# A change to a kernel

A Trainium2 kernel in Tile. Each change is traced through the code before it is run; then its result is given, and at the end why.

## The inputs

From the reference program:

~~~python
D_MODEL = 2048
BATCH = 1
SEQ = 512
DEPTH = 2
DEC_BATCH = 8
DEC_SEQ = 16
PAST_LEN = 512
CHUNK = 64
Q_BLOCK = 128
N_MIXERS = 2
N_SB_LAYERS = (DEPTH + 1) // 2
N_GLA_LAYERS = DEPTH // 2
SB_HEADS = 16
SB_HEAD_DIM = D_MODEL // SB_HEADS
SB_WIDTH = SB_HEADS * SB_HEAD_DIM
GLA_HEADS = 4
GLA_DK = (D_MODEL // 2) // GLA_HEADS
GLA_DV = D_MODEL // GLA_HEADS
GLA_GATE_RANK = 16
GLA_TAU = 16.0
GLA_IN = 2 * GLA_HEADS * GLA_DK + 2 * GLA_HEADS * GLA_DV + GLA_GATE_RANK
EPS = 1e-6
kernel_name = "sb_gla_hybrid_stream_step"
_drawn_inputs = setup_inputs
def setup_inputs(seed: int = 0) -> dict:
    key = jax.random.key(seed)
    ks = jax.random.split(key, 18)
    nrm = lambda k, shape, s: jax.random.normal(k, shape, jnp.float32) * s
    D = D_MODEL
    return {
        "x_prompt": nrm(ks[0], (BATCH, SEQ, D), 1.0),
        "x_sample": nrm(ks[1], (DEC_BATCH, DEC_SEQ, D), 1.0),
        "cache_sb_k": nrm(ks[2], (N_SB_LAYERS, DEC_BATCH, PAST_LEN, SB_HEADS, SB_HEAD_DIM), 1.0),
        "cache_sb_v": nrm(ks[3], (N_SB_LAYERS, DEC_BATCH, PAST_LEN, SB_HEADS, SB_HEAD_DIM), 1.0),
        "state_gla": nrm(ks[4], (N_GLA_LAYERS, DEC_BATCH, GLA_HEADS, GLA_DK, GLA_DV), 1.0),
        "c_prompt": nrm(ks[5], (BATCH, D), 1.0),
        "c_sample": nrm(ks[6], (DEC_BATCH, D), 1.0),
        "w_ada": nrm(ks[7], (DEPTH, D, 3 * D), 0.5 * D ** -0.5),
        "b_ada": nrm(ks[8], (DEPTH, 3 * D), 0.01),
        "norm_g": 1.0 + nrm(ks[9], (DEPTH, D), 0.01),
        "sb_w_in": nrm(ks[10], (N_SB_LAYERS, D, 4 * SB_WIDTH), D ** -0.5),
        "sb_w_out": nrm(ks[11], (N_SB_LAYERS, SB_WIDTH, D), SB_WIDTH ** -0.5),
        "gla_w_in": nrm(ks[12], (N_GLA_LAYERS, D, GLA_IN), D ** -0.5),
        "gla_w_a2": nrm(ks[13], (N_GLA_LAYERS, GLA_GATE_RANK, GLA_HEADS * GLA_DK), GLA_GATE_RANK ** -0.5),
        "gla_b_a": nrm(ks[14], (N_GLA_LAYERS, GLA_HEADS * GLA_DK), 0.1),
        "gla_norm_g": 1.0 + nrm(ks[15], (N_GLA_LAYERS, GLA_HEADS * GLA_DV), 0.01),
        "gla_w_out": nrm(ks[16], (N_GLA_LAYERS, GLA_HEADS * GLA_DV, D), (GLA_HEADS * GLA_DV) ** -0.5),
        "final_norm_g": 1.0 + nrm(ks[17], (D,), 0.01),
    }
def setup_inputs(seed=0):
    import zlib
    import numpy as np
    out = dict(_drawn_inputs(seed))
    spreads = {}
    factors = {'norm_g': 4.673, 'gla_norm_g': 51.159, 'final_norm_g': 31.798, 'gla_b_a': 3.318}
    for name, (base, spread) in spreads.items():
        noise = np.random.default_rng([zlib.crc32(name.encode()), seed]).standard_normal(out[name].shape)
        drawn = base * np.exp(spread * noise) if base else spread * noise
        out[name] = __import__('jax').numpy.asarray(drawn.astype(out[name].dtype))
    for name, factor in factors.items():
        out[name] = (out[name] * factor).astype(out[name].dtype)
    return out
~~~

## The kernel

This version passes the check below. Parts that the changes do not touch are left out, as marked.

~~~python
from contextlib import ExitStack
import concourse.bass as bass
import concourse.tile as tile
from concourse import mybir
from concourse.masks import make_identity
from concourse._compat import with_exitstack
F32 = mybir.dt.float32
F32R = mybir.dt.float32r
U32 = mybir.dt.uint32
BF16 = mybir.dt.bfloat16
AF = mybir.ActivationFunctionType
ALU = mybir.AluOpType
P = 128
D = 2048
KT = D // P
NP = 512
NB = 8
NT = 16
T = NP + NB * NT
NSEQ = NB + 1
HALF = T // 2
PAST = 512
HEADS = 16
GH = 4
NK = 1024
EPS = 1e-6
NEG = -1.0e30
ZSCALE = 128 ** -0.5
TOK = T // P
WR = 4
NKEEP = 5
@with_exitstack
def hybrid_step_kernel(ctx: ExitStack, tc: tile.TileContext, A: dict, O: list):
    nc = tc.nc
    PS = bass.MemoryType.PSUM
    y_p, y_s, kp_o, vp_o, ks_o, vs_o, sp_o, ss_o = O
    mm = nc.tensor.matmul
    act = nc.scalar.activation
    dve = nc.vector
    def load(out, in_):
        nc.sync.dma_start(out=out, in_=in_)
    def store(out, in_):
        nc.sync.dma_start(out=out, in_=in_)
    cp = ctx.enter_context(tc.tile_pool(name="cp", bufs=1))
    hp = ctx.enter_context(tc.tile_pool(name="hp", bufs=1))
    wp = ctx.enter_context(tc.tile_pool(name="wp", bufs=3))
    ps = ctx.enter_context(tc.tile_pool(name="ps", bufs=1, space=PS))
    dp = ctx.enter_context(tc.tile_pool(name="dp", bufs=1, space=bass.MemoryType.DRAM))
    def bank(tag):
        bufs = {"mm": 5, "z": 1, "tp": 2}[tag]
        return ps.tile([P, 512], F32, tag=tag, name=f"ps_{tag}", bufs=bufs)
    ident = cp.tile([P, P], F32, name="ident")
    make_identity(nc, ident)
    mask_p = cp.tile([P, P], F32, name="mask_p")
    nc.gpsimd.memset(mask_p, 0.0)
    nc.gpsimd.affine_select(out=mask_p, in_=mask_p, pattern=[[-1, P]], base=0,
                            channel_multiplier=1, compare_op=ALU.is_gt, fill=NEG)
    mask_n = cp.tile([P, 32], F32, name="mask_n")
# ... lines 59 to 69 left out
    zero_c = cp.tile([P, 1], F32, name="zero_c")
    nc.gpsimd.memset(zero_c, 0.0)
    mhalf = cp.tile([P, TOK], F32, name="mhalf")
    nc.gpsimd.memset(mhalf, -0.5)
    crow = cp.tile([120, P], F32, name="crow")
    load(crow[0:32, :], A["norm_g"].rearrange("l (k d) -> (l k) d", d=P))
    load(crow[32:48, :], A["gla_norm_g"].rearrange("l (k d) -> (l k) d", d=P))
    load(crow[48:56, :], A["gla_b_a"].rearrange("l (k d) -> (l k) d", d=P))
    load(crow[56:120, :], A["b_ada"][:, :2 * D].rearrange("l (k d) -> l k d", d=P))
    cols = cp.tile([P, 120], F32, name="cols")
    sh_t = [cp.tile([P, KT, NSEQ], F32, name=f"sh{i}") for i in range(2)]
    sc_t = [cp.tile([P, KT, NSEQ], F32, name=f"sc{i}") for i in range(2)]
    gate_d = [dp.tile([NSEQ, D], F32, name=f"gate{i}") for i in range(2)]
    hs = [slice(0, HALF), slice(HALF, T)]
    st_d = {n: [[dp.tile([P, w], F32, name=f"{n}_{h}_{d}") for d in range(2)] for h in range(GH)]
            for n, w in (("k", 256), ("v", 512))}
    x1_d = [dp.tile([P, D], F32, name=f"x1_{a}") for a in range(TOK)]
    og_d = [[dp.tile([P, T], F32, name=f"og{l}_{k}") for k in range(KT)] for l in range(2)]
    def wpiece(src, a, n, pool=wp, bufs=2):
        r = wp.tile([P, 1024], F32, tag="wr", name="wr", bufs=WR)[:, :a * n]
        h, lo = (pool.tile([P, 1024], F32R, tag=t, name=t, bufs=bufs)[:, :a * n] for t in ("wh", "wl"))
        load(r.rearrange("p (a n) -> p a n", a=a), src)
        nc.scalar.copy(h, r)
        dve.tensor_tensor(lo, r, h.bitcast(F32), op=ALU.subtract)
        v = "p (a n) -> p a n"
        return h.rearrange(v, a=a), lo.rearrange(v, a=a)
    def ada_mod(pool, wpool, wtag, wbufs, i, k0, n):
        w, each = 64 * n, 4 // n
        acc = bank("mm")
        src = A["w_ada"][i].rearrange("(p kt) (t n) -> p kt t n", kt=KT, t=3)
        for kt in range(0, KT, each):
            r = wpool.tile([P, 1024], F32, tag=wtag, name=wtag, bufs=wbufs)
            for e in range(each):
                load(r[:, 4 * w * e:4 * w * e + 4 * w].rearrange("p (t n) -> p t n", t=2),
                     src[:, kt + e, 0:2, P * k0:P * k0 + 2 * w])
            r4 = r.rearrange("p (e q c) -> p e q c", e=each, q=4)
            for e in range(each):
                for q in range(4):
                    mm(acc[32 * q:32 * q + 32, :w], cT[:, kt + e, :], r4[:, e, q, :],
                       start=kt + e == 0, stop=kt + e == KT - 1)
            if kt + each < KT:
                yield
        row = pool.tile([P, 256], F32, tag="ada_r", name="ada_r", bufs=2)[:, :w]
        dve.tensor_copy(row, acc[:, :w])
        tp = bank("tp")
        ns = n // 2
        for s in range(ns):
            nc.tensor.transpose(tp[:, P * s:P * s + P], row[:, P * s:P * s + P], ident)
        v = tp[:, :P * ns].rearrange("p (s t h r) -> p t h s r", s=ns, t=2, h=2)
        for h in range(2):
            ks = slice(k0 + ns * h, k0 + ns * h + ns)
            def col(c0):
                return cols[:, c0 + ks.start:c0 + ks.stop].unsqueeze(2).to_broadcast([P, ns, NSEQ])
            sh, sc, b0 = sh_t[i][:, ks, :], sc_t[i][:, ks, :], 56 + 32 * i
            dve.tensor_tensor(sh, v[:, 0, h, :, :NSEQ], col(b0), op=ALU.add)
            dve.scalar_tensor_tensor(sc, v[:, 1, h, :, :NSEQ], 1.0, col(b0 + KT), op0=ALU.add, op1=ALU.add)
            dve.tensor_tensor(sc, sc, col(16 * i), op=ALU.mult)
        yield
    def ada_gate(pool, i):
        bias = pool.tile([P, 512], F32, tag="ada_bg", name="ada_bg")
# ... lines 130 to 134 left out
        for kt in range(KT):
            for hf in range(2):
                r = wp.tile([P, 1024], F32, tag="wr", name="wr", bufs=WR)
# ... lines 138 to 150 left out
    def rstd_of(pool, ss, n, name):
        w = ss.shape[1]
        ms = pool.tile([P, w], F32, tag=name + "_ms", name=name + "_ms")
        nc.gpsimd.tensor_scalar(ms, ss, 1.0 / n, EPS, op0=ALU.mult, op1=ALU.add)
        r = pool.tile([P, w], F32, tag=name + "_r", name=name + "_r")
        nc.gpsimd.tensor_tensor(r, ms, mhalf[:, :w], op=ALU.pow)
        return r
    def rstd_row(pool, ss, bc, a):
        r = rstd_of(pool, ss, D, "nrm")
        wide = pool.tile([P, P], F32, tag="rstd_w", name="rstd_w", bufs=2)
        dve.tensor_copy(wide, r.to_broadcast([P, P]))
        tp = bank("tp")
        mm(tp[:, :P], wide, ident, start=True, stop=True)
        nc.scalar.copy(bc[:, P * a:P * a + P], tp[:, :P])
    def modulate(pool, i, kt, xT, bc):
        h = hp.tile([P, T], F32R, tag=f"hh{kt}", name=f"hh{kt}")
        t = pool.tile([P, T], F32, tag="mod", name="mod", bufs=3)
# ... lines 168 to 174 left out
        lo = hp.tile([P, T], F32R, tag=f"hl{kt}", name=f"hl{kt}")
        act(h[:, :NP], t[:, :NP], AF.Identity, bias=b0)
        nc.scalar.copy(h[:, NP:], t[:, NP:])
        dve.scalar_tensor_tensor(lo[:, :NP], t[:, :NP], b0, h[:, :NP].bitcast(F32),
                                 op0=ALU.add, op1=ALU.subtract)
        dve.tensor_tensor(lo[:, NP:], t[:, NP:], h[:, NP:].bitcast(F32), op=ALU.subtract)
        return h, lo
    def x_src(a):
        if a < 4:
            return A["x_prompt"][0, P * a:P * a + P, :]
        return A["x_sample"].rearrange("b t d -> (b t) d")
    FULL = [(4 * n, 4) for n in range(4)]
    fill, rate = iter(()), 1
    def more():
        for _ in range(rate):
            next(fill, None)
    def ws_gemm(hT, w, n0, evac, segs=FULL):
        acc = [[bank("mm") for _ in hs] for _ in range(2)]
        src = w.rearrange("(kt p) n -> p kt n", p=P)
        k_first, k_last = segs[0][0], segs[-1][0] + segs[-1][1] - 1
        for k0, nk in segs:
            wh, wl = wpiece(src[:, k0:k0 + nk, n0:n0 + 256], nk, 256)
            for half in range(2):
                c = slice(P * half, P * half + P)
                for k4 in range(nk):
                    kt = k0 + k4
                    h, lo = hT[kt]
                    for l, r, last in ((wh, h, False), (wh, lo, False), (wl, h, True)):
                        for nt, s in enumerate(hs):
                            mm(acc[half][nt][:, :HALF], l[:, k4, c], r[:, s],
                               start=kt == k_first and l is wh and r is h,
                               stop=kt == k_last and last)
                if k0 == segs[-1][0]:
                    for nt in range(2):
                        evac(half, nt, acc[half][nt][:, :HALF])
            more()
    def hs_gemm256(hT, w, n0, evac, segs=FULL):
        acc = [bank("mm") for _ in range(3)]
        src = w.rearrange("(kt p) n -> p kt n", p=P)
        k_first, k_last = segs[0][0], segs[-1][0] + segs[-1][1] - 1
        for k0, nk in segs:
            wh, wl = wpiece(src[:, k0:k0 + nk, n0:n0 + 256], nk, 256)
            for g in range(3):
                for a in range(2 * g, min(2 * g + 2, TOK)):
                    o = acc[g][:, 256 * (a % 2):256 * (a % 2) + 256]
                    c = slice(P * a, P * a + P)
                    for k4 in range(nk):
                        kt = k0 + k4
                        h, lo = hT[kt]
                        for l, r, first, last in ((h, wh, True, False), (h, wl, False, False), (lo, wh, False, True)):
                            mm(o, l[:, c], r[:, k4, :], start=kt == k_first and first and a % 2 == 0,
                               stop=kt == k_last and last, skip_group_check=True)
                if k0 == segs[-1][0]:
                    for a in range(2 * g, min(2 * g + 2, TOK)):
                        evac(a, acc[g][:, 256 * (a % 2):256 * (a % 2) + 256])
            more()
    def hs_gemm512(hT, w, n0, evac, mid=None, toks=range(TOK), piece=wpiece):
        acc = {a: bank("mm") for a in toks}
        src = w.rearrange("(kt p) n -> p kt n", p=P)
        for pc in range(8):
            if pc == 2 and mid is not None:
                mid()
            for k2 in range(2):
                hT[2 * pc + k2]
            wh, wl = piece(src[:, 2 * pc:2 * pc + 2, n0:n0 + 512], 2, 512)
            for a in toks:
                c = slice(P * a, P * a + P)
                for k2 in range(2):
                    kt = 2 * pc + k2
                    h, lo = hT[kt]
                    for l, r, first, last in ((h, wh, True, False), (h, wl, False, False), (lo, wh, False, True)):
                        mm(acc[a], l[:, c], r[:, k2, :], start=kt == 0 and first, stop=kt == KT - 1 and last)
                if pc == 7:
                    evac(a, acc[a])
            more()
    class Branch(dict):
        def __init__(self, layer):
            self.layer, self.on_chip = layer, {}
        def __missing__(self, kt):
            r = self.on_chip.get(kt)
            if r is None:
                r = wp.tile([P, 1024], F32, tag="wr", name="og_in", bufs=WR)[:, :T]
                load(r, og_d[self.layer][kt])
            h = hp.tile([P, T], F32R, tag=f"hh{kt}", name=f"hh{kt}")
            lo = hp.tile([P, T], F32R, tag=f"hl{kt}", name=f"hl{kt}")
            nc.scalar.copy(h, r)
            dve.tensor_tensor(lo, r, h.bitcast(F32), op=ALU.subtract)
            self[kt] = h, lo
            return self[kt]
    def abreast(units, n):
        going = []
        while units or going:
            while units and len(going) < n:
                going.append(units.pop(0))
            going = [u for u in going if next(u, u) is not u]
    def gate_bc(pool, i, c):
        g = pool.tile([P, 2, 512], F32, tag="gate_bc", name="gate_bc", bufs=2)
        cs = slice(512 * c, 512 * c + 512)
        load(g[:, 0, :], gate_d[i][0, cs].partition_broadcast(P))
        for b in range(NB):
            load(g[NT * b:NT * b + NT, 1, :], gate_d[i][1 + b, cs].partition_broadcast(NT))
        return g
    l0 = ExitStack()
    ad = l0.enter_context(tc.tile_pool(name="ad", bufs=1, reuse_waits="tile"))
    qp = l0.enter_context(tc.tile_pool(name="qp", bufs=2, reuse_waits="tile"))
    cT = ad.tile([P, KT, 32], F32, name="cT")
    nc.gpsimd.memset(cT, 0.0)
    def put(dst, eng, part):
        def evac(half, nt, pt):
            o = dst[:, half, hs[nt]]
            if part:
                dve.tensor_tensor(o, pt, o, op=ALU.add)
            else:
                eng(o, pt)
        return evac
    def put_rows(dst, part):
        def evac(a, pt):
            if part:
                dve.tensor_tensor(dst[:, a, :], pt, dst[:, a, :], op=ALU.add)
            else:
                nc.scalar.copy(dst[:, a, :], pt)
        return evac
    def silu_times(o, z):
        sg = qp.tile([P, HALF], F32, tag="sg", name="sg")
        act(sg, z, AF.Sigmoid)
        dve.tensor_tensor(sg, z, sg, op=ALU.mult)
        dve.tensor_tensor(o, o, sg, op=ALU.mult)
    def put_silu(o):
        def evac(half, nt, pt):
            silu_times(o[:, half, hs[nt]], pt)
        return evac
    def head_tiles():
        q, k = (qp.tile([P, 2, T], F32, tag=n, name=n) for n in ("q", "k"))
        return q, k, qp.tile([P, TOK, 256], F32, tag="v", name="v")
    def project(t, p, segs, part, values=True):
        q, k, v = t
        w, n0, end = A["sb_w_in"][0], 256 * p, segs[-1] == FULL[-1]
        ws_gemm(h1, w, n0 + D, put(k, dve.tensor_copy, part), segs)
        ws_gemm(h1, w, n0, put(q, nc.scalar.copy, part), segs)
        if end:
            key_rows(k, n0)
        if values:
            project_values(v, p, segs, part)
    def project_values(v, p, segs, part):
        w, n0, end = A["sb_w_in"][0], 256 * p, segs[-1] == FULL[-1]
        hs_gemm256(h1, w, n0 + 2 * D, put_rows(v, part), segs)
        if end:
            store(vp_rows[:, n0:n0 + 256].rearrange("(a p) n -> p a n", p=P), v[:, :4, :])
            store(vs_rows[:, n0:n0 + 256], v[:, 4, :])
    kp_rows = kp_o.rearrange("l b t h d -> (l b t) (h d)")
    vp_rows = vp_o.rearrange("l b t h d -> (l b t) (h d)")
    ks_rows = ks_o.rearrange("l b t h d -> (l b t) (h d)")
    vs_rows = vs_o.rearrange("l b t h d -> (l b t) (h d)")
    def key_rows(k, n0):
        kr = qp.tile([P, TOK, 256], F32, tag="kr", name="kr", bufs=1)
        for g in range(3):
            tp = bank("tp")
            toks = range(2 * g, min(2 * g + 2, TOK))
            for a in toks:
                for hh in range(2):
                    c = 256 * (a % 2) + P * hh
                    nc.tensor.transpose(tp[:, c:c + P], k[:, hh, P * a:P * a + P], ident)
            dve.tensor_copy(kr[:, toks.start:toks.stop, :],
                            tp[:, :256 * len(toks)].rearrange("p (a n) -> p a n", n=256))
        store(kp_rows[:, n0:n0 + 256].rearrange("(a p) n -> p a n", p=P), kr[:, :4, :])
        store(ks_rows[:, n0:n0 + 256], kr[:, 4, :])
    h1 = []
    pairs = [head_tiles() for _ in range(2)]
    zg0 = qp.tile([P, 2, T], F32, tag="o", name="zg0")
    with tc.tile_pool(name="st", bufs=1, reuse_waits="tile") as st:
        c9 = st.tile([P, NSEQ, KT], F32, name="c9")
        load(c9[:, 0, :], A["c_prompt"][0].rearrange("(p kt) -> p kt", kt=KT))
        load(c9[:, 1:, :], A["c_sample"].rearrange("r (p kt) -> p r kt", kt=KT))
        dve.tensor_copy(cT[:, :, :NSEQ], c9.rearrange("p r kt -> p kt r"))
        tp = bank("tp")
        nc.tensor.transpose(tp[:, :120], crow, ident[:120, :120])
        dve.tensor_copy(cols, tp[:, :120])
        xT = [hp.tile([P, T], F32, tag=f"hl{kt}", name=f"xT{kt}") for kt in range(KT)]
        bc = st.tile([P, T], F32, name="rstd_bc")
        for a in range(TOK):
            ss2 = st.tile([P, 2], F32, tag="ss2", name="ss2", bufs=2)
            for hf in range(2):
                xr = st.tile([P, 1024], F32, tag="xr", name="xr", bufs=3)
                load(xr, x_src(a)[:, 1024 * hf:1024 * hf + 1024])
                junk = st.tile([P, 1024], BF16, tag="junk", name="junk", bufs=1)
                act(junk, xr, AF.Square, accum_out=ss2[:, hf:hf + 1])
                for k4 in range(2):
                    tp = bank("tp")
                    for s in range(4):
                        c = 512 * k4 + P * s
                        nc.tensor.transpose(tp[:, P * s:P * s + P], xr[:, c:c + P], ident)
                    for s in range(4):
                        e = nc.scalar.copy if s % 2 else dve.tensor_copy
                        e(xT[8 * hf + 4 * k4 + s][:, P * a:P * a + P], tp[:, P * s:P * s + P])
            ss = st.tile([P, 1], F32, tag="ss", name="ss", bufs=2)
            dve.tensor_tensor(ss, ss2[:, 0:1], ss2[:, 1:2], op=ALU.add)
            rstd_row(st, ss, bc, a)
        segs = [(0, 2), (2, 2)] + FULL[1:]
        for n, (k0, nk) in enumerate(segs + [(KT, 0)]):
            if nk:
                for _ in ada_mod(st, st, "ar", 3, 0, k0, nk):
                    pass
            if n:
                for p in range(2):
                    project(pairs[p], p, segs[n - 1:n], n > 1, p == 0)
                ws_gemm(h1, A["sb_w_in"][0], 3 * D, put(zg0, nc.scalar.copy, n > 1), segs[n - 1:n])
            for kt in range(k0, k0 + nk):
                h1.append(modulate(st, 0, kt, xT[kt], bc))
    def rest_of_ada():
        yield from ada_gate(ad, 0)
        for k0, nk in FULL:
            yield from ada_mod(ad, wp, "wr", WR, 1, k0, nk)
        yield from ada_gate(ad, 1)
    fill = rest_of_ada()
    og0, og1 = Branch(0), Branch(1)
    with tc.tile_pool(name="at", bufs=2, reuse_waits="tile") as at:
        zeros = zero_c.to_broadcast([P, 544])
        a_new = [at.tile([P, P], F32, name=f"a_new{m}", bufs=1) for m in range(4)]
        for m in range(4):
            nc.gpsimd.memset(a_new[m], 0.0)
        def stick(z, zn, n):
            w = n + (32 if zn is not None else 0)
            s1 = at.tile([P, 544], F32, tag="s1", name="s1")
            k1 = at.tile([P, 545], F32, tag="k1", name="k1")
            act(k1[:, :n], z, AF.Sigmoid, scale=-ZSCALE)
            act(s1[:, :n], z, AF.Sigmoid, scale=ZSCALE)
            if zn is not None:
                act(k1[:, n:w], zn, AF.Sigmoid, scale=-ZSCALE)
                act(s1[:, n:w], zn, AF.Sigmoid, scale=ZSCALE)
            nc.gpsimd.memset(k1[:, w:w + 1], 1.0)
            kr = k1[:, :w][:, ::-1]
            dve.tensor_tensor_scan(kr, kr, zeros[:, :w], 1.0, ALU.mult, ALU.add)
            return s1, k1
        def prompt_unit(hh, qb, q, k, v, out):
            n = P * (qb + 1)
            qs = slice(P * qb, P * qb + P)
            z = bank("z")
            mm(z[:, :n], q[:, hh, qs], k[:, hh, :n], start=True, stop=True)
            dve.tensor_tensor(z[:, qs], z[:, qs], mask_p, op=ALU.add)
            s1, k1 = stick(z[:, :n], None, n)
            dve.tensor_tensor(s1[:, :n], s1[:, :n], k1[:, 1:n + 1], op=ALU.mult)
            yield
            tp = bank("tp")
            for kb in range(qb + 1):
                c = slice(P * kb, P * kb + P)
                nc.tensor.transpose(tp[:, c], s1[:, c], ident)
            aT = at.tile([P, 5, P], F32, tag="aT", name="aT")
            nc.scalar.copy(aT[:, :qb + 1, :], tp[:, :n].rearrange("p (b t) -> p b t", t=P))
            yield
            o = bank("tp")
            for kb in range(qb + 1):
                mm(o[:, :P], v[:, kb, P * hh:P * hh + P], aT[:, kb, :], start=kb == 0, stop=kb == qb)
            nc.scalar.copy(out[:, hh, qs], o[:, :P])
        def sample_unit(p, m, q, k, v, out):
            tok = slice(NP + 32 * m, NP + 32 * m + 32)
            V, KTs = [], []
            for bi in range(2):
                b = 2 * m + bi
                kc = at.tile([P, 4, 256], F32, tag="kc", name="kc")
                vc = at.tile([P, 4, 256], F32, tag="vc", name="vc", bufs=3)
                for t, s in ((kc, "cache_sb_k"), (vc, "cache_sb_v")):
                    src = A[s][0, b].rearrange("(c p) h d -> p c (h d)", p=P)
                    load(t, src[:, :, 256 * p:256 * p + 256])
                V.append(vc)
                for hh in range(2):
                    tp = bank("tp")
                    for c in range(4):
                        nc.tensor.transpose(tp[:, P * c:P * c + P], kc[:, c, P * hh:P * hh + P], ident)
                    kt = at.tile([P, PAST], F32, tag="kt", name="kt", bufs=4)
                    (nc.scalar.copy if hh else dve.tensor_copy)(kt, tp)
                    KTs.append(kt)
                yield
            z, zn = bank("z"), bank("tp")
            for j in range(4):
                hh, bi = j // 2, j % 2
                mm(z[32 * j:32 * j + 32, :], q[:, hh, tok], KTs[2 * bi + hh], start=True, stop=True)
            for j in range(4):
                hh = j // 2
                mm(zn[32 * j:32 * j + 32, :32], q[:, hh, tok], k[:, hh, tok], start=True, stop=True)
            dve.tensor_tensor(zn[:, :32], zn[:, :32], mask_n, op=ALU.add)
            s1, k1 = stick(z, zn[:, :32], PAST)
            dve.tensor_tensor(s1[:, :PAST], s1[:, :PAST], k1[:, 1:PAST + 1], op=ALU.mult)
            an = a_new[m]
            dve.tensor_tensor(an[:, 32 * m:32 * m + 32], s1[:, PAST:PAST + 32], k1[:, PAST + 1:PAST + 33], op=ALU.mult)
            yield
            aT = at.tile([P, 5, P], F32, tag="aT", name="aT")
            tp = bank("tp")
            for c in range(4):
                nc.tensor.transpose(tp[:, P * c:P * c + P], s1[:, P * c:P * c + P], ident)
            nc.scalar.copy(aT[:, :4, :], tp.rearrange("p (b t) -> p b t", t=P))
            tp = bank("tp")
            nc.tensor.transpose(tp[:, :P], an, ident)
            dve.tensor_copy(aT[:, 4, :], tp[:, :P])
            yield
            o = bank("tp")
            for kb in range(5):
                for j in range(4):
                    hh, bi = j // 2, j % 2
                    hc = slice(P * hh, P * hh + P)
                    rhs = V[bi][:, kb, hc] if kb < 4 else v[:, 4, hc]
                    mm(o[32 * j:32 * j + 32, :P], aT[:, kb, 32 * j:32 * j + 32], rhs,
                       start=kb == 0, stop=kb == 4)
            osb = at.tile([P, P], F32, tag="osb", name="osb")
            dve.tensor_copy(osb, o[:, :P])
            tp = bank("tp")
            nc.tensor.transpose(tp[:, :P], osb, ident)
            for hh in range(2):
                zv = out[:, hh, tok].rearrange("p (b t) -> p b t", b=2)
                ov = tp[:, 64 * hh:64 * hh + 96].rearrange("p (b t) -> p b t", b=2)[:, :, :NT]
                dve.tensor_copy(zv, ov)
        def attention(p):
            q, k, v = pairs[p]
            o = qp.tile([P, 2, T], F32, tag="o", name="o")
            units = []
            for m in range(4):
                units.append(sample_unit(p, m, q, k, v, o))
                for n in (2 * m, 2 * m + 1):
                    units.append(prompt_unit(n // 4, n % 4, q, k, v, o))
            abreast(units, 4)
            return o
        def gate(p, o):
            if p:
                ws_gemm(h1, A["sb_w_in"][0], 256 * p + 3 * D, put_silu(o))
            else:
                for hh in range(2):
                    for s in hs:
                        silu_times(o[:, hh, s], zg0[:, hh, s])
            for hh in range(2):
                if p < LATE:
                    store(og_d[0][2 * p + hh], o[:, hh, :])
                else:
                    og0.on_chip[2 * p + hh] = o[:, hh, :]
        NPAIR = HEADS // 2
        LATE = NPAIR - 2
        outs = []
        for p in range(NPAIR):
            rate = 1 + p % 2
            outs.append(attention(p))
            if p == 0:
                project_values(pairs[1][2], 1, FULL, False)
            if 1 <= p < NPAIR - 1:
                pairs.append(head_tiles())
                project(pairs[p + 1], p + 1, FULL, False)
            if p < LATE:
                gate(p, outs[p])
        for p in range(LATE, NPAIR):
            gate(p, outs[p])
        for kt in og0.on_chip:
            og0[kt]
        for _ in fill:
            pass
    l0.close()
    wa = cp.tile([P, KT, 32], F32R, name="wa")
    wr = wp.tile([P, 1024], F32, tag="wr", name="wr", bufs=WR)[:, :256].rearrange("p (k n) -> p k n", k=KT)
    load(wr, A["gla_w_in"][0].rearrange("(kt p) n -> p kt n", p=P)[:, :, 6144:6160])
    nc.scalar.copy(wa[:, :, :16], wr)
    dve.tensor_tensor(wa[:, :, 16:], wr, wa[:, :, :16].bitcast(F32), op=ALU.subtract)
    h2 = []
    with tc.tile_pool(name="o0", bufs=1, reuse_waits="tile") as po:
        ss4 = po.tile([P, TOK, 4], F32, name="ss4")
        xT = po.tile([P, KT, T], F32, name="xT1")
        bc = po.tile([P, T], F32, name="rstd_bc1")
        for c in range(4):
            cs = slice(512 * c, 512 * c + 512)
            xc = po.tile([P, TOK, 512], F32, tag="xc", name="xc", bufs=2)
            got = {}
            def mid():
                got["g"] = gate_bc(po, 0, c)
                for a in range(TOK):
                    load(xc[:, a, :], x_src(a)[:, cs])
            def add(a, pt):
                t = po.tile([P, 512], F32, tag="gy", name="gy", bufs=2)
                dve.tensor_tensor(t, pt, got["g"][:, a // 4, :], op=ALU.mult)
                dve.tensor_tensor(xc[:, a, :], xc[:, a, :], t, op=ALU.add)
                store(x1_d[a][:, cs], xc[:, a, :])
                junk = po.tile([P, 512], F32, tag="junk", name="junk", bufs=1)
                act(junk, xc[:, a, :], AF.Square, accum_out=ss4[:, a, c:c + 1])
                tp = bank("tp")
                for s in range(4):
                    nc.tensor.transpose(tp[:, P * s:P * s + P], xc[:, a, P * s:P * s + P], ident)
                nc.scalar.copy(xT[:, 4 * c:4 * c + 4, P * a:P * a + P], tp.rearrange("p (s t) -> p s t", s=4))
                if c == 3:
                    ss = po.tile([P, 1], F32, tag="ss", name="ss", bufs=2)
                    dve.tensor_reduce(out=ss, in_=ss4[:, a, :], axis=mybir.AxisListType.X, op=ALU.add)
                    rstd_row(po, ss, bc, a)
            hs_gemm512(og0, A["sb_w_out"][0], 512 * c, add, mid)
        for kt in range(KT):
            h2.append(modulate(po, 1, kt, xT[:, kt, :], bc))
    with tc.tile_pool(name="gl", bufs=1, reuse_waits="tile") as gl:
        mask_g = [gl.tile([P, P], F32, name=f"mask_g{n}") for n in range(2)]
# ... lines 565 to 571 left out
        reset = gl.tile([P, T], BF16, name="reset")
# ... lines 573 to 575 left out
        qz = [gl.tile([P, 2, P], F32, name=f"qz{n}") for n in range(2)]
# ... lines 577 to 580 left out
        for kt in range(KT):
# ... lines 582 to 585 left out
        alr = gl.tile([32, T], F32, name="alr")
        for nt, s in enumerate(hs):
            dve.tensor_copy(alr[:, s], acc[nt][:32, :HALF])
        def decay(h):
            b = gl.tile([P, 2, T], F32, tag="b", name="b")
            wa2 = gl.tile([32, 256], F32, tag="wa2", name="wa2")
            for n in range(2):
                load(wa2[16 * n:16 * n + 16, :], A["gla_w_a2"][0][:, 256 * h:256 * h + 256])
            y = gl.tile([P, 2, T], F32, tag="y", name="y")
# ... lines 595 to 608 left out
        IT = 1.0 / 16.0
        b = decay(0)
        for h in range(GH):
            bp = b[:, :, :NP].rearrange("p d (c t) -> p d c t", t=P)
            bs = b[:, :, NP:].rearrange("p d (c t) -> p d c t", t=NT)
            e1 = gl.tile([P, 2, 4], F32, tag="e1", name="e1", bufs=2)
            el = gl.tile([P, 2, 4], F32, tag="el", name="el", bufs=2)
            ed = gl.tile([P, 2, 4], F32, tag="ed", name="ed", bufs=2)
            es = gl.tile([P, 2, NB], F32, tag="es", name="es", bufs=2)
# ... lines 618 to 624 left out
            m = gl.tile([P, 2, 4], F32, tag="m", name="m", bufs=2)
# ... lines 626 to 629 left out
            qT = gl.tile([P, 2, T], F32, tag="q", name="q", bufs=2)
            kT = gl.tile([P, 2, T], F32, tag="k", name="k", bufs=2)
            def put(dst, sign, f, b=b):
                def evac(half, nt, pt):
                    e = gl.tile([P, HALF], F32, tag="e", name="e", bufs=2)
                    act(e, b[:, half, hs[nt]], AF.Exp, scale=sign * IT)
                    dve.scalar_tensor_tensor(dst[:, half, hs[nt]], pt, f, e, op0=ALU.mult, op1=ALU.mult)
                return evac
            v = gl.tile([P, TOK, 512], F32, tag="v", name="v")
            def values():
                hs_gemm512(h2, w_in, 2 * NK + 512 * h, lambda a, pt: nc.scalar.copy(v[:, a, :], pt))
# ... lines 641 to 649 left out
            sr = gl.tile([P, 4, T], F32, tag="sr", name="sr")
            def gates():
                for g2 in range(2):
                    def put_r(half, nt, pt, g2=g2):
                        kt = 2 * g2 + half
                        e = gl.tile([P, HALF], F32, tag="e", name="e", bufs=2)
                        act(e, pt, AF.Exp, scale=-1.0)
                        dve.tensor_scalar(e, e, 1.0e37, 1.0, op0=ALU.min, op1=ALU.add)
                        dve.reciprocal(e, e)
                        gc = cols[:, 32 + 4 * h + kt:33 + 4 * h + kt]
                        dve.scalar_tensor_tensor(sr[:, kt, hs[nt]], pt, gc, e, op0=ALU.mult, op1=ALU.mult)
                    ws_gemm(h2, w_in, 2 * NK + D + 512 * h + 256 * g2, put_r)
            if last:
                raw = [gl.tile([P, 2, T], F32, tag=n, name=n + "_raw", bufs=2) for n in ("q", "k")]
            else:
                gates()
            def attend(t0, mask):
                c = slice(t0, t0 + P)
                pt = bank("tp")
                for dt in range(2):
                    mm(pt[:, :P], kT[:, dt, c], qT[:, dt, c], start=dt == 0, stop=dt == 1)
                a = gl.tile([P, P], F32, tag="aT", name="aT", bufs=2)
                nc.gpsimd.memset(a, 0.0)
                dve.copy_predicated(a, mask.bitcast(U32), pt[:, :P])
                return a
            def finish(t0, o):
                s1 = gl.tile([P, 1], F32, tag="oss", name="oss", bufs=2)
                on = gl.tile([P, 512], F32, tag="on", name="on")
# ... lines 678 to 695 left out
            kd = gl.tile([P, 2, P], F32, tag="kd", name="kd")
# ... lines 697 to 704 left out
            for x, n, name in ((tp[:, :256], 256, "k"), (v[:, 4, :], 512, "v")):
                hi = gl.tile([P, n], F32R, tag=name + "hi", name=name + "hi")
                lo = gl.tile([P, n], F32R, tag=name + "lo", name=name + "lo")
# ... lines 708 to 711 left out
                out = gl.tile([112, 4, n], F32R, tag=name + "st", name=name + "st")
# ... lines 713 to 719 left out
            def prompt_core(S):
                for c in range(4):
                    t0 = P * c
                    a = attend(t0, mask_g[0])
                    if c:
                        s1 = gl.tile([P, 2, 512], F32, tag="S1", name="S1")
# ... lines 726 to 738 left out
                    kr = gl.tile([P, 256], F32, tag="kr", name="kr", bufs=3)
                    nc.scalar.copy(kr, tp[:, :256])
                    yield
                    for dt in range(2):
# ... lines 743 to 746 left out
                        if c:
                            dve.scalar_tensor_tensor(S[:, dt, :], S[:, dt, :], el[:, dt, c:c + 1], u,
                                                     op0=ALU.mult, op1=ALU.add)
                    yield
                store(sp_o[0, 0, h].rearrange("(d p) v -> p d v", p=P), S)
            def sample_core():
# ... lines 753 to 756 left out
                for e in range(2):
                    for dt in range(2):
                        s0s = []
                        for m in range(4):
                            s0 = gl.tile([P, 512], F32, tag="s0", name="s0", bufs=5)
                            load(s0, A["state_gla"][0, 2 * m + e, h, P * dt:P * dt + P, :])
                            s0s.append(s0)
                        for m in range(4):
                            mm(o[32 * m:32 * m + 32, :], qz[e][:, dt, 32 * m:32 * m + 32], s0s[m],
                               start=False, stop=e == 1 and dt == 1, skip_group_check=True)
                        yield
                        for m in range(4):
# ... lines 769 to 771 left out
                            dve.scalar_tensor_tensor(s0s[m], s0s[m], es[:, dt, 2 * m + e:2 * m + e + 1], pt,
                                                     op0=ALU.mult, op1=ALU.add)
                            store(ss_o[0, 2 * m + e, h, P * dt:P * dt + P, :], s0s[m])
                            if m % 2:
                                yield
                finish(NP, o)
            S = gl.tile([P, 2, 512], F32, tag="S", name="S")
            abreast([prompt_core(S), sample_core()], 2)
            if last:
                gates()
            for s in range(4):
                if last:
                    dve.tensor_tensor(sr[:, s, :], raw[s // 2][:, s % 2, :], sr[:, s, :], op=ALU.mult)
                    og1.on_chip[4 * h + s] = sr[:, s, :]
                    og1[4 * h + s]
                else:
                    store(og_d[1][4 * h + s], sr[:, s, :])
    with tc.tile_pool(name="o1", bufs=1, reuse_waits="tile") as po:
        ss4 = po.tile([P, TOK, 4], F32, name="ss4f")
        x2 = po.tile([P, TOK, D], F32, name="x2")
        gf = po.tile([P, D], F32, name="gf")
        for c in range(4):
            cs = slice(512 * c, 512 * c + 512)
            got = {}
            def mid():
                if c == 0:
                    load(gf, A["final_norm_g"].partition_broadcast(P))
                got["g"] = gate_bc(po, 1, c)
                for a in range(TOK):
                    load(x2[:, a, cs], x1_d[a][:, cs])
            def add(a, pt):
                t = po.tile([P, 512], F32, tag="gy", name="gy", bufs=2)
                dve.tensor_tensor(t, pt, got["g"][:, a // 4, :], op=ALU.mult)
                dve.tensor_tensor(x2[:, a, cs], x2[:, a, cs], t, op=ALU.add)
                junk = po.tile([P, 512], F32, tag="junk", name="junk", bufs=1)
                act(junk, x2[:, a, cs], AF.Square, accum_out=ss4[:, a, c:c + 1])
                if c < 3:
                    nc.gpsimd.tensor_tensor(x2[:, a, cs], x2[:, a, cs], gf[:, cs], op=ALU.mult)
                    return
                ss = po.tile([P, 1], F32, tag="ssf", name="ssf", bufs=2)
                dve.tensor_reduce(out=ss, in_=ss4[:, a, :], axis=mybir.AxisListType.X, op=ALU.add)
                r = rstd_of(po, ss, D, "fin")
                dst = y_p[0, P * a:P * a + P, :] if a < 4 else y_s.rearrange("b t d -> (b t) d")
                dve.scalar_tensor_tensor(x2[:, a, cs], x2[:, a, cs], r, gf[:, cs], op0=ALU.mult, op1=ALU.mult)
                store(dst[:, cs], x2[:, a, cs])
                act(x2[:, a, :1024], x2[:, a, :1024], AF.Copy, scale=r)
                store(dst[:, :1024], x2[:, a, :1024])
                (nc.gpsimd if a < 4 else dve).tensor_scalar(x2[:, a, 1024:1536], x2[:, a, 1024:1536], r, None,
                                                            op0=ALU.mult)
                store(dst[:, 1024:1536], x2[:, a, 1024:1536])
            if c < 3:
                hs_gemm512(og1, A["gla_w_out"][0], 512 * c, add, mid)
                continue
            kept = []
            for toks in ((0, 1, 2), (3,), (4,)):
                todo = iter(range(8))
                def piece(*what):
                    n = next(todo)
                    if n < len(kept):
                        return kept[n]
                    if n >= NKEEP:
                        return wpiece(*what)
                    kept.append(wpiece(*what, po, NKEEP))
                    return kept[n]
                hs_gemm512(og1, A["gla_w_out"][0], 512 * c, add, mid if toks[0] == 0 else None, toks, piece)
_INS = ["x_prompt", "x_sample", "cache_sb_k", "cache_sb_v", "state_gla", "c_prompt", "c_sample",
        "w_ada", "b_ada", "norm_g", "sb_w_in", "sb_w_out", "gla_w_in", "gla_w_a2", "gla_b_a",
        "gla_norm_g", "gla_w_out", "final_norm_g"]
_OUTS = [(1, 512, 2048), (8, 16, 2048), (1, 1, 512, 16, 128), (1, 1, 512, 16, 128),
         (1, 8, 16, 16, 128), (1, 8, 16, 16, 128), (1, 1, 4, 256, 512), (1, 8, 4, 256, 512)]
def kernel(**inputs):
    import numpy as _np
    import concourse.bacc as _bacc
    import concourse.tile as _tile
    from concourse.bass_utils import run_bass_kernel_spmd as _run
    nc = _bacc.Bacc("TRN2", target_bir_lowering=False, num_devices=1, dynamic_dma_scratch_size=1024)
    arrays, args = {}, {}
    for name in _INS:
        a = _np.ascontiguousarray(inputs[name])
        arrays[f"in_{name}_dram"] = a
        args[name] = nc.dram_tensor(f"in_{name}_dram", a.shape, mybir.dt.from_np(a.dtype), kind="ExternalInput").ap()
    outs = [nc.dram_tensor(f"out_{i}_dram", shape, F32, kind="ExternalOutput").ap() for i, shape in enumerate(_OUTS)]
    with _tile.TileContext(nc, schedule_with_timeline_sim=True) as tc:
        hybrid_step_kernel(tc, args, outs)
    r = _run(nc, [arrays], core_ids=[0])
    return tuple(r.results[0][f"out_{i}_dram"] for i in range(len(_OUTS)))
~~~

## The check

Each version is built for the chip and then run in the instruction-level simulator with its race detector on. The run must end, and the outputs must be finite and agree with the reference within bounds. A version can fail by a data race, a semaphore race, a deadlock, NaN or inf, wrong values, a read of memory that it has not written, or a refusal by the build. The simulator fills memory that was never written with NaN and refuses most reads of bytes that still belong to an earlier tile. Tile gives a tile its slot at its first write; tiles of one tag take their slots in the order in which the code first writes them, while other ready work may be reordered; a deadlock over slots is found when the kernel is built.

## Change 1, to the kernel above

~~~diff
--- before.py
+++ after.py
@@ -28,7 +28,6 @@
 ZSCALE = 128 ** -0.5
 TOK = T // P
 WR = 4
-NKEEP = 5
 @with_exitstack
 def hybrid_step_kernel(ctx: ExitStack, tc: tile.TileContext, A: dict, O: list):
     nc = tc.nc
@@ -247,6 +246,21 @@
                 if pc == 7:
                     evac(a, acc[a])
             more()
+    def by_groups(pool, keep):
+        def gemm(hT, w, n0, evac, mid):
+            kept = []
+            for toks in ((0, 1, 2), (3,), (4,)):
+                todo = iter(range(8))
+                def piece(*what):
+                    n = next(todo)
+                    if n < len(kept):
+                        return kept[n]
+                    if n >= keep:
+                        return wpiece(*what)
+                    kept.append(wpiece(*what, pool, keep))
+                    return kept[n]
+                hs_gemm512(hT, w, n0, evac, mid if toks[0] == 0 else None, toks, piece)
+        return gemm
     class Branch(dict):
         def __init__(self, layer):
             self.layer, self.on_chip = layer, {}
@@ -308,7 +322,7 @@
         return q, k, qp.tile([P, TOK, 256], F32, tag="v", name="v")
     def project(t, p, segs, part, values=True):
         q, k, v = t
-        w, n0, end = A["sb_w_in"][0], 256 * p, segs[-1] == FULL[-1]
+        w, n0, end = A["sb_w_in"][0], 256 * p, sum(segs[-1]) == KT
         ws_gemm(h1, w, n0 + D, put(k, dve.tensor_copy, part), segs)
         ws_gemm(h1, w, n0, put(q, nc.scalar.copy, part), segs)
         if end:
@@ -316,7 +330,7 @@
         if values:
             project_values(v, p, segs, part)
     def project_values(v, p, segs, part):
-        w, n0, end = A["sb_w_in"][0], 256 * p, segs[-1] == FULL[-1]
+        w, n0, end = A["sb_w_in"][0], 256 * p, sum(segs[-1]) == KT
         hs_gemm256(h1, w, n0 + 2 * D, put_rows(v, part), segs)
         if end:
             store(vp_rows[:, n0:n0 + 256].rearrange("(a p) n -> p a n", p=P), v[:, :4, :])
@@ -350,29 +364,29 @@
         nc.tensor.transpose(tp[:, :120], crow, ident[:120, :120])
         dve.tensor_copy(cols, tp[:, :120])
         xT = [hp.tile([P, T], F32, tag=f"hl{kt}", name=f"xT{kt}") for kt in range(KT)]
+        xl = [st.tile([P, 512], F32, name=f"xl{n}") for n in range(4 * TOK - KT)]
         bc = st.tile([P, T], F32, name="rstd_bc")
         for a in range(TOK):
-            ss2 = st.tile([P, 2], F32, tag="ss2", name="ss2", bufs=2)
-            for hf in range(2):
-                xr = st.tile([P, 1024], F32, tag="xr", name="xr", bufs=3)
-                load(xr, x_src(a)[:, 1024 * hf:1024 * hf + 1024])
-                junk = st.tile([P, 1024], BF16, tag="junk", name="junk", bufs=1)
-                act(junk, xr, AF.Square, accum_out=ss2[:, hf:hf + 1])
-                for k4 in range(2):
-                    tp = bank("tp")
-                    for s in range(4):
-                        c = 512 * k4 + P * s
-                        nc.tensor.transpose(tp[:, P * s:P * s + P], xr[:, c:c + P], ident)
-                    for s in range(4):
-                        e = nc.scalar.copy if s % 2 else dve.tensor_copy
-                        e(xT[8 * hf + 4 * k4 + s][:, P * a:P * a + P], tp[:, P * s:P * s + P])
+            ss4 = st.tile([P, 4], F32, tag="ss4", name="ss4", bufs=2)
+            for q in range(4):
+                n = 4 * a + q
+                xr = hp.tile([P, 512], F32, tag=f"hh{n}", name="xr") if n < KT else xl[n - KT]
+                load(xr, x_src(a)[:, 512 * q:512 * q + 512])
+                junk = st.tile([P, 512], BF16, tag="junk", name="junk", bufs=1)
+                act(junk, xr, AF.Square, accum_out=ss4[:, q:q + 1])
+                tp = bank("tp")
+                for s in range(4):
+                    nc.tensor.transpose(tp[:, P * s:P * s + P], xr[:, P * s:P * s + P], ident)
+                for s in range(4):
+                    e = nc.scalar.copy if s % 2 else dve.tensor_copy
+                    e(xT[4 * q + s][:, P * a:P * a + P], tp[:, P * s:P * s + P])
             ss = st.tile([P, 1], F32, tag="ss", name="ss", bufs=2)
-            dve.tensor_tensor(ss, ss2[:, 0:1], ss2[:, 1:2], op=ALU.add)
+            dve.tensor_reduce(out=ss, in_=ss4, axis=mybir.AxisListType.X, op=ALU.add)
             rstd_row(st, ss, bc, a)
         segs = [(0, 2), (2, 2)] + FULL[1:]
         for n, (k0, nk) in enumerate(segs + [(KT, 0)]):
             if nk:
-                for _ in ada_mod(st, st, "ar", 3, 0, k0, nk):
+                for _ in ada_mod(st, st, "ar", 6, 0, k0, nk):
                     pass
             if n:
                 for p in range(2):
@@ -485,12 +499,10 @@
         def attention(p):
             q, k, v = pairs[p]
             o = qp.tile([P, 2, T], F32, tag="o", name="o")
-            units = []
-            for m in range(4):
-                units.append(sample_unit(p, m, q, k, v, o))
-                for n in (2 * m, 2 * m + 1):
-                    units.append(prompt_unit(n // 4, n % 4, q, k, v, o))
-            abreast(units, 4)
+            S = [sample_unit(p, m, q, k, v, o) for m in range(4)]
+            U = [prompt_unit(n // 4, n % 4, q, k, v, o) for n in range(8)]
+            units = [S[0],U[0],S[1],U[1],S[2],U[2],S[3]]+U[3:4]+U[:3:-1]
+            abreast(units, 5)
             return o
         def gate(p, o):
             if p:
@@ -819,21 +831,7 @@
                 (nc.gpsimd if a < 4 else dve).tensor_scalar(x2[:, a, 1024:1536], x2[:, a, 1024:1536], r, None,
                                                             op0=ALU.mult)
                 store(dst[:, 1024:1536], x2[:, a, 1024:1536])
-            if c < 3:
-                hs_gemm512(og1, A["gla_w_out"][0], 512 * c, add, mid)
-                continue
-            kept = []
-            for toks in ((0, 1, 2), (3,), (4,)):
-                todo = iter(range(8))
-                def piece(*what):
-                    n = next(todo)
-                    if n < len(kept):
-                        return kept[n]
-                    if n >= NKEEP:
-                        return wpiece(*what)
-                    kept.append(wpiece(*what, po, NKEEP))
-                    return kept[n]
-                hs_gemm512(og1, A["gla_w_out"][0], 512 * c, add, mid if toks[0] == 0 else None, toks, piece)
+            (hs_gemm512 if c < 3 else by_groups(po, 5))(og1, A["gla_w_out"][0], 512 * c, add, mid)
 _INS = ["x_prompt", "x_sample", "cache_sb_k", "cache_sb_v", "state_gla", "c_prompt", "c_sample",
         "w_ada", "b_ada", "norm_g", "sb_w_in", "sb_w_out", "gla_w_in", "gla_w_a2", "gla_b_a",
         "gla_norm_g", "gla_w_out", "final_norm_g"]
~~~

### Trace

1. Hunks in order.
   - The constant `NKEEP` goes; its value 5 is now passed to `by_groups`.
   - `by_groups(pool, keep)` is added, a closure around `hs_gemm512` and `wpiece`, tags `wh`/`wl`.
   - In `project` and `project_values`, `end` becomes `sum(segs[-1]) == KT`.
   - In the `st` pool, tag `xr` (3 x 4096 bytes) goes. Quarter rows of 512 columns land in `hp` tags `hh0..hh15` and in new tiles `xl0..xl3`; `ss2` becomes `ss4`; `junk` halves; one `tp` bank serves each quarter.
   - Tag `ar` goes from 3 to 6 buffers.
   - `attention` gets a new unit order, and `abreast` runs 5 instead of 4. This touches tags `kc` (2), `vc` (3), `kt` (4), `s1`, `k1`, `aT` (2 each) and PSUM tags `z` (1) and `tp` (2).
   - The last projection calls `by_groups(po, 5)` for `c == 3`.

2. `by_groups`: does every name and position match? `hs_gemm512(hT, w, n0, evac, mid if toks[0] == 0 else None, toks, piece)` follows the signature `(hT, w, n0, evac, mid=None, toks, piece)`. `wpiece(*what, pool, keep)` gives `src, a, n, pool, bufs` = (…, 2, 512, po, 5). Group (0,1,2) keeps pieces 0 to 4 and loads 5 to 7 afresh. Groups (3,) and (4,) return the kept 0 to 4. `todo` is rebuilt for each group, and `kept` lives for one call, made only at `c == 3`. This is the removed code with the constant written as an argument, and no other printed line uses `NKEEP`. Closed.

3. `end`: the segments are (0,2), (2,2), (4,4), (8,4), (12,4), with sums 2, 4, 8, 12, 16. Only (12,4) equals `KT` = 16, and `FULL[-1]` is (12,4). For `segs=FULL` the last is also (12,4). Same truth value everywhere. Closed.

4. The `x` load: are all quarters placed and read in time? For a = 0, q = 0..3, n = 0..3 and the tags are `hh0..hh3`. For a = 3, n = 12..15. For a = 4, n = 16..19 gives `xl[0..3]`, and `4 * TOK - KT` = 4 tiles. Transposes of `xr[:, 0:512]` go to `xT[4q+s]`, so q = 3, s = 3 reaches `xT[15]`. All 16 tiles get all five column blocks.
   Could `modulate`'s `hh{kt}` tile overwrite a live quarter? The later tile of tag `hh{kt}` waits for release of `xr`, whose readers (Square and four transposes) wait on nothing from `modulate`. No cycle. The larger tile sets the slot size, 2560 bytes, and [P, 512] F32 is 2048.
   `ss4` has its four columns each written by one `accum_out` before `tensor_reduce` along X; the result is the sum that `rstd_of` divides by D. The VectorE reduction runs along the free dimension, which is legal. Closed.

5. `ar` at 6 buffers only lengthens a rotation; each tile is read by matmuls that finish independently of later loads. No slot cycle comes from more buffers.

6. Space while `st` is open, in bytes. `hp`: 32 x 2560 = 81920. `wp`: 4 x 4096 + 4 x 4096 = 32768. `qp`: q, k, v, o at 10240 each, kr 5120, sg 2560 = 48640. `st`: c9 576, bc 2560, xl 8192, junk 1024, ar 24576, ada_r 2048, rstd_w 1024, mod 7680, small tiles about 220: about 47900. Printed `cp`: about 6520. Printed `ad`: 6144. Sum about 223900 against 224 x 1024 = 229376, less the kernel's DMA scratch size of 1024 = 228352. About 4.4 KB remain for tiles in left-out lines (`cp` lines 59 to 69, `ada_gate`). The printed part fits; the total cannot be formed, so no finding rests here.

7. `attention`: is every unit run? `U[3:4]` is U3 and `U[:3:-1]` is U7, U6, U5, U4, so 4 sample and 8 prompt units appear once each. Coverage is right; the order is what needs tracing.

8. The first rounds of `abreast(units, 5)`: `going` = [S0, U0, S1, U1, S2]. Three sample units start together. With the old list and n = 4, `going` was [S0, U0, U1, S1]; U0 and U1 ended in round 3 and were replaced by U2 and U3, and S2 entered only after S0 and S1 ended in round 5. So in rounds 1 to 3 two sample units were live before, and three are now.
   Round 1 first writes of tag `kt` (`bufs=4`), in code order: S0 b0 writes kt1, kt2; S1 writes kt3, kt4; S2 writes kt5, kt6. Round 2: S0 b1 writes kt7, kt8.

9. Can kt5 to kt8 get slots? Four slots are held by kt1..kt4. The readers are `mm(z[32 * j:32 * j + 32, :], q[:, hh, tok], KTs[2 * bi + hh], ...)`. For S0 these are j = 0: kt1, j = 1: kt7, j = 2: kt2, j = 3: kt8.
   S0's j = 0 is ready early once `z` is free from U0 and U1, and it releases kt1; kt5 (S2) takes that slot. Taking the looser reading, j = 2 may go ahead of j = 1, since it touches other partitions; kt2 is released and kt6 (S2) takes it. Now kt7 needs a slot. The holders are kt3, kt4 (S1) and kt5, kt6 (S2).

10. Who can release one of those? kt3 and kt4 are read by S1's `z` matmuls, and kt5 and kt6 by S2's. Tag `z` has one buffer, and S0's `z` is first written before S1's. S0's `z` is released only after `stick` reads all of it, which needs j = 1 and j = 3, hence kt7 and kt8. So kt7 waits for S1's `z`, S1's `z` waits for S0's `z`, and S0's `z` waits for kt7. On the stricter reading, with j = 1 before j = 2, the stop comes one tile earlier, at kt6.

11. Does the same count stop the old order? There, kt1, kt2 (S0) and kt3, kt4 (S1) come first, then kt5, kt6 are S0's own second pair. S0's j = 0 frees kt1, kt5 takes it, j = 1 runs and frees kt5, kt6 takes that slot, and j = 2 and j = 3 run. Then kt7, kt8 of S1 find slots. So two live sample units fit four `kt` slots and three do not; the passing count is explained.

12. Tag `vc` (`bufs=3`) repeats the fault: S0, S1, S2 take vc1..vc3 in round 1, and S0's second `vc` is fourth. vc1 is released only after S0's final `o` matmuls, which need S0's completed `z`, blocked in step 10. Tag `kc` (2) is not a cause: each `kc` is read only by its own transposes, though their `tp` banks drain through the blocked `kt` copies.

13. Could reordering rescue it? Reordering cannot change the first-write order inside tag `kt`, and steps 9 and 10 already allowed every ready matmul to run ahead. The cycle holds on every schedule. It lies in slots, so the build should find it at p = 0 of `attention`.

14. Weighing: steps 2 to 5 close, and step 6 leaves a small open risk of a space refusal. The certain fault is the cycle over `kt` and `z` with three sample units abreast. The forecast is a deadlock, found while the kernel is built.

Verdict before the run: it deadlocks (chance of passing: 4 in 100).

### Result

The version deadlocked.

~~~text
DeadlockException: Deadlock detected!
Tile ada_bg_10208 (needed by I-10209, InstDMACopy from kernel.py::40) is waiting for a slot of tag 'ada_bg' (without tag= or offset=, a tile's tag is its name) of pool 'ad' (bufs=1); all of that tag's slots are held by ada_bg_3518.
Tile vc_2988 (needed by I-2990, InstDMACopy from kernel.py::40) is waiting for a slot of tag 'vc' (without tag= or offset=, a tile's tag is its name) of pool 'at' (bufs=3); all of that tag's slots are held by vc_2914, vc_2942, vc_2970.
Tile sg_3753 (needed by I-3754, InstActivation from kernel.py::313) is waiting for a slot of tag 'sg' (without tag= or offset=, a tile's tag is its name) of pool 'qp' (bufs=2); all of that tag's slots are held by sg_3745, sg_3749.
Tile kc_3032 (needed by I-3034, InstDMACopy from kernel.py::40) is waiting for a slot of tag 'kc' (without tag= or offset=, a tile's tag is its name) of pool 'at' (bufs=2); all of that tag's slots are held by kc_2987, kc_3009.
Tile ps_z_3074 (needed by I-3076, InstMatmult from kernel.py::464) is waiting for a slot of tag 'z' of pool 'ps' (bufs=1); all of that tag's slots are held by ps_z_3050.
Tile kt_2985 (needed by I-2986, InstTensorCopy from kernel.py::458) is waiting for a slot of tag 'kt' (without tag= or offset=, a tile's tag is its name) of pool 'at' (bufs=4); all of that tag's slots are held by kt_2929, kt_2950, kt_2957, kt_2978.
Tile ps_tp_2998 (needed by I-2999, InstMatmult from kernel.py::456) is waiting for a slot of tag 'tp' of pool 'ps' (bufs=2); all of that tag's slots are held by ps_tp_2980, ps_tp_2991.
Tile k_4301 (needed by I-4523, InstTensorCopy from kernel.py::302) is waiting for a slot of tag 'k' (without tag= or offset=, a tile's tag is its name) of pool 'qp' (bufs=2); all of that tag's slots are held by k_189, k_192.
[cut]
~~~

## Trying a fix

Steps 8 to 12 found it, on step 10's stricter reading: `kt_2985` is kt6, behind kt2 to kt5 (`kt_2929`, `kt_2950`, `kt_2957`, `kt_2978`). `vc_2988` is step 12's fourth `vc`; `ps_z_3074` waits behind `ps_z_3050`. Only the width 5 need go. The message is cut.

~~~diff
--- before.py
+++ after.py
@@ -503,5 +503,5 @@
             U = [prompt_unit(n // 4, n % 4, q, k, v, o) for n in range(8)]
             units = [S[0],U[0],S[1],U[1],S[2],U[2],S[3]]+U[3:4]+U[:3:-1]
-            abreast(units, 5)
+            abreast(units, 4)
             return o
         def gate(p, o):
~~~

With four abreast, S2 enters in round 4, after both earlier `z` products of round 3 in code, so kt9 and kt10 find slots. The fourth and fifth `vc` wait only for S0's round 5, which needs neither; the eighth waits for S2's round 8. Tags `s1` and `aT` always wait on earlier code. No space is added. The new order, the quarter-row loads and the uncounted space remain risks, all judged small. Chance of passing: 88 in 100.

The patched version passed the check.

The run confirms that four units abreast, in the changed order, end the deadlock; the patched version was not run on a chip. The patch cures the fault and gives up the overlap of a fifth unit, while the new order and the other hunks stay. No run tested more buffers for both `kt` and `vc`, nor whether they fit.

## Why change 1 failed

The task gives the rule: a tile takes its slot at its first write, in code order within a tag. When all slots of its tag are held, an older unit's later tile is therefore safe only if one of the holders before it can be released without it. Before the change, the width of 4 and two prompt units among the first four kept a third sample unit out until the first two had written both cache halves.

On a chip. The build stops while the instructions are being ordered, so no program exists and nothing reaches a chip.

The trace in hindsight. Steps 8 to 10 decided it, and step 12 named the `vc` wait that the message also prints. Step 12 missed that S[0]'s final `o` products also read its second `vc` itself, through `V[bi]`, so that wait is a cycle even with enough `kt` slots. Step 11 is false in "two live sample units fit four `kt` slots and three do not": the patched version has S[0], S[1] and S[2] live in round four, because S[2] replaces an ended prompt unit while the first two end in round five. What matters is three first halves queued before S[0]'s second half.

Step 9's looser reading, where kt6 gets a slot, did not occur; step 10's stricter one did. The pass also settles the space doubt of step 6, since the tiles are the same.

To carry over. When a change raises how many generator units are interleaved or reorders them, write out each tag's first writes in round order and check that the oldest unit's later tiles get slots before younger units hold them all until their own later tiles.
